# Transformer block with sparse and memory attention, convolution and gated feed-forward

A Trainium2 kernel in Tile, and a series of changes to it. Each change is traced through the code, then its result is given.

The kernel normalises the token rows, projects them, runs memory attention and sparse attention, adds a convolution branch, merges three gated branches and ends with a gated feed-forward network. The fp32 operands of most products are split into a high part by `nc.scalar` and a low part by `nc.vector` or `nc.gpsimd`, and `mm3` adds three matmuls into PSUM. The last projection and the feed-forward products use seven block products with pre-added operands in place of eight; for the gate and up products `norm_h` and `pieces` build the sums. Tiles come from pools with a fixed number of slots per tag, and large intermediates pass through DRAM tiles such as `zd`, `es` and `ad`. Tile derives the semaphores from the accesses, and `follow` adds edges that only order the schedule.

## The inputs

The reference program's inputs, by name, type and shape:

~~~text
x: float32 [1, 1024, 1024]
mem: float32 [1, 256, 1024]
norm_mix: float32 [1, 1024]
w_in: float32 [1, 1024, 5912]
nsa_qk_norm: float32 [1, 4, 64]
cmp_pos: float32 [1, 2, 32, 64]
cmp_w1: float32 [1, 2, 2048, 256]
cmp_w2: float32 [1, 2, 256, 64]
w_nsa_out: float32 [1, 512, 1024]
conv_w: float32 [1, 31, 1, 512]
conv_b: float32 [1, 512]
conv_ln_g: float32 [1, 512]
conv_ln_b: float32 [1, 512]
w_conv_out: float32 [1, 512, 1024]
norm_mem: float32 [1, 1024]
w_mem_kv: float32 [1, 1024, 1024]
mem_qk_norm: float32 [1, 2, 128]
w_mem_out: float32 [1, 512, 1024]
w_out: float32 [1, 1024, 1024]
norm_ffn: float32 [1, 1024]
w_gate: float32 [1, 1024, 2816]
w_up: float32 [1, 1024, 2816]
w_down: float32 [1, 2816, 1024]
~~~

## The kernel

This version passes the check below. Parts that the changes do not touch are left out, as marked.

~~~python
from contextlib import ExitStack
import concourse.bass as bass
import concourse.tile as tile
from concourse import mybir
from concourse.masks import make_identity
from concourse._compat import with_exitstack
F32 = mybir.dt.float32
F32R = mybir.dt.float32r
BF16 = mybir.dt.bfloat16
AF = mybir.ActivationFunctionType
OP = mybir.AluOpType
AX = mybir.AxisListType
PSUM = bass.MemoryType.PSUM
DRAM = bass.MemoryType.DRAM
P = 128
S = 1024
D = 1024
NT = S // P
KT = D // P
FF = 2816
MEM = 256
NEG = -1.0e30
BIG = 3.0e38
RMS_EPS = 1e-6
LN_EPS = 1e-5
C_Q, C_KC, C_VC, C_KV, C_G, C_A, C_AG, C_QM, C_GM = 0, 512, 640, 768, 1280, 1304, 1816, 2328, 2840
TAPS = 31
FILL, TAP = 2000000, 1000000
ORDER = mybir.DependencyInfo(mybir.DependencyClass.NoSync, mybir.DependencyReason.DATA)
N_EARLY = 12
WB, SPREAD = 6, 84
TAP_LEAD = 12
N_MAIN, N_W, N_F = 16, 3, 2
# ... lines 34 to 38 left out
):
# ... lines 40 to 43 left out
    cp = ctx.enter_context(tc.tile_pool(name="consts", bufs=1))
    slabs = ctx.enter_context(tc.tile_pool(name="slabs", bufs=N_MAIN))
    wsp = ctx.enter_context(tc.tile_pool(name="wsp", bufs=N_W))
    wfp = ctx.enter_context(tc.tile_pool(name="wfp", bufs=N_F))
    stage = ctx.enter_context(tc.tile_pool(name="stage", bufs=2))
    t4p = ctx.enter_context(tc.tile_pool(name="t4p", bufs=4))
    t2p = ctx.enter_context(tc.tile_pool(name="t2p", bufs=6))
    fstp = ctx.enter_context(tc.tile_pool(name="fstp", bufs=1))
    fzp = ctx.enter_context(tc.tile_pool(name="fzp", bufs=2))
    smp = ctx.enter_context(tc.tile_pool(name="smp", bufs=12))
    cnt = [3, 2, 2]
    psp = [ctx.enter_context(tc.tile_pool(name=f"psp{i}", bufs=c, space=PSUM)) for i, c in enumerate(cnt)]
    pfp = ctx.enter_context(tc.tile_pool(name="pfp", bufs=8 - sum(cnt), space=PSUM))
    drp = ctx.enter_context(tc.tile_pool(name="drp", bufs=1, space=DRAM))
    count = [0]
    def nm(s):
        count[0] += 1
        return f"{s}_{count[0]}"
    def slab(shape, dt=F32R):
        return slabs.tile([P] + shape, dt, tag="slab", name=nm("slab"))
    def wslab(shape, dt=F32R):
        return wsp.tile([P] + shape, dt, tag="wsl", name=nm("wsl"))
    def fslab(shape, dt=F32R):
        return wfp.tile([P] + shape, dt, tag="fsl", name=nm("fsl"))
    turn = [0, 0, 0]
    def anyslab(shape, dt=F32R):
        turn[0] += 1
        return (fslab if turn[0] % 5 in (2, 4) else wslab)(shape, dt)
    def t4(shape, dt=F32):
        return t4p.tile([P] + shape, dt, tag="t4", name=nm("t4"))
    def t2(shape, dt=F32, p=P):
        return t2p.tile([p] + shape, dt, tag="t2", name=nm("t2"))
    def small(n):
        if n > 8:
            return smp.tile([P, n], F32, tag="smw", name=nm("smw"), bufs=3)
        return smp.tile([P, n], F32, tag="sm", name=nm("sm"))
    order = [i for j in range(max(cnt)) for i, c in enumerate(cnt) if j < c]
    def bank(shape, dt=F32, p=P, at=None):
        if at is None:
            turn[1] += 1
            at = order[turn[1] % len(order)]
        return psp[at].tile([p] + shape, dt, tag=f"ps{at}", name=nm("ps"))
    def fbank(shape, dt=F32, p=P):
        return pfp.tile([p] + shape, dt, tag="pf", name=nm("pf"))
    def anybank(shape, dt=F32, p=P):
        turn[2] += 1
        j = turn[2] % 8
        return fbank(shape, dt, p) if j == 7 else bank(shape, dt, p, order[j])
    def const(shape, dt, name, p=P):
        return cp.tile([p] + shape, dt, tag=name, name=name)
    class low:
        def __init__(self, by):
            self.by = by
        def __enter__(self):
            self.was = tc.cur_priority
            tc.cur_priority = self.was + self.by
        def __exit__(self, *a):
            tc.cur_priority = self.was
    def sub(eng, o, a, b):
        eng.tensor_tensor(o, a, b, op=OP.subtract)
    def split(hi, lo, src, eng=None):
        m = nc.scalar.copy(hi, src)
        return m, (eng or nc.vector).tensor_tensor(lo, src, hi.bitcast(F32), op=OP.subtract)
    roots = []
    def recip_rms(ss, n, eps, w):
        r = small(w)
        roots.append(nc.scalar.activation(r, ss, AF.Sqrt, scale=1.0 / n, bias=eps).ins)
        q = small(w)
        nc.vector.reciprocal(q, r)
        return q
    products = []
    def mm(o, a, b, start, stop):
        m = nc.tensor.matmul(o, a, b, start=start, stop=stop)
        n = 1
        for d in o.shape[1:]:
            n *= d
        products.append((m.ins, n if a.dtype == F32R else 4 * n))
        return m
    def mm3(o, ah, al, bh, bl, start, stop):
        first = mm(o, ah, bh, start, False)
        mm(o, ah, bl, False, False)
        mm(o, al, bh, False, stop)
        return first
    warm = small(1)
    nc.vector.memset(warm, 1.0)
    nc.scalar.activation(warm, warm, AF.Sqrt)
    eye = t2([P])
    make_identity(nc, eye)
    identr = const([P], F32R, "identr")
    nc.vector.tensor_copy(identr, eye)
    ident = identr.bitcast(F32)
    ones = const([P], F32, "ones")
    nc.vector.memset(ones, 1.0 / 512)
    strip = const([768], BF16, "strip")
    nc.gpsimd.memset(strip, 0.0)
    nc.gpsimd.affine_select(strip[:, :P], strip[:, :P], pattern=[[1, P]], base=0, channel_multiplier=-1,
                            compare_op=OP.is_gt, fill=NEG)
    nc.gpsimd.affine_select(strip[:, 640:], strip[:, 640:], pattern=[[-1, P]], base=0, channel_multiplier=1,
                            compare_op=OP.is_ge, fill=NEG)
    cmask = const([NT, 64], BF16, "cmask")
    nc.gpsimd.memset(cmask, 0.0)
    nc.gpsimd.affine_select(cmask, cmask, pattern=[[P, NT], [-16, 64]], base=-31, channel_multiplier=1,
                            compare_op=OP.is_ge, fill=NEG)
    rowok = const([1], F32, "rowok")
    nc.gpsimd.memset(rowok, 1.0)
    nc.gpsimd.affine_select(rowok, rowok, pattern=[[0, 1]], base=-31, channel_multiplier=1,
                            compare_op=OP.is_ge, fill=0.0)
    spent = const([1024], F32, "spent")
    gn = spent[:, 0:256].rearrange("p (a d) -> p a d", a=4)
    gm = spent[:, 256:512].rearrange("p (a d) -> p a d", a=2)
    cw = const([4, TAPS + 3], F32, "cw")
    pos = const([2, 16], F32, "pos")
    w2s = spent[:, 512:768].rearrange("p (s j d) -> p s j d", s=2, j=2)
    gsb = spent[:, 768:960].rearrange("p (t c) -> p t c", t=NT)
    rqm = const([NT, 4], F32, "rqm")
    rqn = spent[:, 960:1024].rearrange("p (t h) -> p t h", t=NT)
    klast = const([2, P], F32R, "klast")
    vcmp = const([2, P], F32R, "vcmp")
    pd = drp.tile([2, 4, 2, 4, 32, 4, P], F32, tag="pd", name="pd")
    zd = drp.tile([3, KT, P, S], F32, tag="zd", name="zd")
    ud = drp.tile([4, P, S], F32, tag="ud", name="ud")
    od = drp.tile([4, P, S], F32, tag="od", name="od")
    md = drp.tile([4, P, 2, S], F32, tag="md", name="md")
    qraw = drp.tile([2, NT, P, 512], F32, tag="qraw", name="qraw")
    qt_m = drp.tile([NT, 4, 32, 4, P], F32, tag="qt_m", name="qt_m")
    qt_n = drp.tile([NT, 2, 2, 32, 4, P], F32, tag="qt_n", name="qt_n")
    gcol = const([2 * KT], F32, "gcol")
    def follow(m, i, why):
        tc.add_manual_dep(m.ins, i.name, ORDER, reason=why)
    his = []
    def norm_row(v, after=None):
        ss = small(1)
        m = nc.scalar.activation(t2([D], BF16), v, AF.Square, accum_out=ss)
        if after is not None:
            follow(m, after, "squares between casts")
        r = recip_rms(ss, D, RMS_EPS, 1)
        nc.vector.tensor_scalar(v, v, r, None, op0=OP.mult)
    def turn_pair(src, g0, dests, after=None):
        for kp in range(4):
            b = turned_pair([src[:, tt, :] for tt in range(2)], kp, after)
            hi, lo = dests(kp)
            for kk in range(2):
                g = gcol[:, g0 + 2 * kp + kk:g0 + 2 * kp + kk + 1]
                his.append(nc.scalar.activation(hi[:, kk], b[:, kk], AF.Copy, scale=g).ins)
                nc.vector.scalar_tensor_tensor(lo[:, kk], b[:, kk], g, hi[:, kk].bitcast(F32), op0=OP.mult,
                                               op1=OP.subtract)
    def turned_pair(js, kp, after=None, at=None):
        b = bank([2, 256], at=at)
        for kk in range(2):
            k = 2 * kp + kk
            for tt in range(2):
                m = nc.tensor.transpose(b[:, kk, tt * P:(tt + 1) * P], js[tt][:, k * P:(k + 1) * P], ident)
                if after is not None:
                    follow(m, after, "tiles by turns with products")
        return b
    XN = [[None] * 4 for _ in range(2)]
    def xn(hl, k, half, a=0, b=512):
        return XN[half][k // 2][:, hl, k % 2, a:b]
    def rows2(src, r0):
        xs = slab([2, D], F32)
        for tt in range(2):
            nc.sync.dma_start(xs[:, tt, :], src[r0 + tt * P:r0 + (tt + 1) * P, :])
        return xs
    def rows_x(tp):
        for tt in range(2):
            norm_row(xin[tp][:, tt, :], his[-1] if tp else None)
    def turn_x(tp):
        half, q = tp // 2, tp % 2
        if q == 0:
            for kp in range(4):
                XN[half][kp] = slab([2, 2, 512])
        turn_pair(xin[tp], 0, lambda kp: tuple(XN[half][kp][:, hl, :, q * 256:(q + 1) * 256] for hl in range(2)),
                  products[-1][0] if tp else None)
    def unit(src, shape, alloc=wslab, eng=None, load=False, after=None):
        if alloc is fslab:
            st = fstp.tile([P] + shape, F32, tag="fst", name=nm("fst"))
        else:
            st = stage.tile([P] + shape, F32, tag="st", name=nm("st"))
# ... lines 222 to 227 left out
    def col_unit(w, c0, n=P, alloc=wslab, eng=None, load=False):
        return unit(w[:, c0:c0 + n].rearrange("(k p) c -> p k c", p=P), [w.shape[0] // P, n], alloc, eng,
                    load)
    def row_units(w, c0, alloc=wslab, eng=None):
        return [unit(w[u * 512:(u + 1) * 512, c0:c0 + 256].rearrange("(k p) c -> p k c", p=P), [4, 256], alloc, eng)
                for u in range(2)]
    def chan_proj(w, half, act=xn, n=P, alloc=bank):
        o = alloc([512])
        for k in range(KT):
            mm3(o[:n], w[:, 0, k, :], w[:, 1, k, :], act(0, k, half), act(1, k, half), k == 0, k == KT - 1)
        return o
# ... lines 239 to 250 left out
    def wide_unit(w, c0, u, alloc=wslab):
        st = stage.tile([P, 2, 512], F32, tag="st", name=nm("st"))
# ... lines 253 to 260 left out
    def wide_rows(w, c0, u):
        return w[u * 256:(u + 1) * 256, c0:c0 + 512].rearrange("(k p) c -> p k c", p=P)
# ... lines 263 to 286 left out
    def stat_rms(stat):
        nc.scalar.activation(stat, stat, AF.Sqrt, scale=stat.shape[2] / 512.0, bias=RMS_EPS)
        nc.vector.reciprocal(stat, stat)
# ... lines 290 to 317 left out
    def gain_mul(t, g):
        a, h, d = t.shape[1:]
        nc.vector.tensor_tensor(t, t, g[:, None, None, :].to_broadcast([P, a, h, d]), op=OP.mult)
# ... lines 321 to 370 left out
    tw = drp.tile([4, 2, P, 2, 512], F32, tag="tw", name="tw")
    def out_rows(kh, dh, u):
        return wide_rows(w_out, dh * 512, 2 * kh + u)
# ... lines 374 to 385 left out
    def tap(ct, s):
        u, acc = U[ct][:, 0], U[ct][:, 1]
        if s == 0:
            return nc.vector.tensor_scalar(acc, u, cw[:, ct, 30:31], cw[:, ct, 31:32], op0=OP.mult, op1=OP.add)
        return nc.vector.scalar_tensor_tensor(acc[:, s:], u[:, :S - s], cw[:, ct, 30 - s:31 - s], acc[:, s:],
                                              op0=OP.mult, op1=OP.add)
# ... lines 392 to 408 left out
    st = stage.tile([P, KT, 24], F32, tag="st", name=nm("st"))
# ... lines 410 to 427 left out
    def compress_in(kind, c0):
# ... lines 429 to 438 left out
        AB = slab([2, 8, 2, 64], F32)
        A, B = AB[:, 0], AB[:, 1]
# ... lines 441 to 459 left out
    def compress_out(kind, hT, after=None):
# ... lines 461 to 465 left out
        if kind == 0:
# ... lines 467 to 469 left out
            kn = t2([64])
            nc.vector.scalar_tensor_tensor(kn, o, r, gn[:, 1, :], op0=OP.mult, op1=OP.mult)
            cat = t2([2, 64], F32R)
            split(cat[:, 0], cat[:, 1], kn)
            return cat
        vr = t2([2, 64], p=64)
        for g in range(2):
            nc.scalar.copy(vr[:, g, :], o[g * 64:(g + 1) * 64, :])
        split(vcmp[:64, :, 0:64], vcmp[:64, :, 64:128], vr)
        nc.scalar.copy(vcmp[64:], vcmp[:64].bitcast(F32))
    def turn_keys(cat, after):
        b = bank([P], F32R)
        follow(nc.tensor.transpose(b, cat.rearrange("p a d -> p (a d)"), identr), after, "turned behind products")
        nc.vector.tensor_copy(klast[:, :, 0:64], b.rearrange("p (g c) -> p g c", g=2).bitcast(F32))
    kin = compress_in(0, C_KC)
# ... lines 485 to 491 left out
    MN = [slab([2, 4, 256]) for _ in range(2)]
    turn_pair(xs, KT, lambda kp: tuple(MN[kp // 2][:, hl, 2 * (kp % 2):2 * (kp % 2) + 2, :] for hl in range(2)))
    def mn(hl, k, half, a, b):
        return MN[k // 4][:, hl, k % 4, a:b]
    KM = slab([2, 4, 256])
    VM = slab([2, 2, 512])
    for hp in range(2):
# ... lines 499 to 503 left out
        heads_norm(ps, kn)
        gain_mul(kn, gm[:, 1, :])
        b = bank([2, 256])
        for h in range(2):
            for tt in range(2):
                nc.tensor.transpose(b[:, h, tt * P:(tt + 1) * P], kn[:, tt, h, :], ident)
        split(KM[:, 0, 2 * hp:2 * hp + 2, :], KM[:, 1, 2 * hp:2 * hp + 2, :], b)
    for hp in range(2):
        ps = tok_proj(row_units(w_mem_kv, 512 + hp * 256), 0, mn)
        split(VM[:, 0, :, hp * 256:(hp + 1) * 256], VM[:, 1, :, hp * 256:(hp + 1) * 256], ps)
    msc, exps, stored = float(P) ** -0.5, [], []
    def mem_qload(u):
        raw = t2([2, 4, 2, 32])
        for tt in range(2):
            nc.sync.dma_start(raw[:, tt], qt_m[2 * (u % 4) + tt, :, :, :, 64 * (u // 4):64 * (u // 4) + 64].rearrange(
                "c r a (h s) -> (c r) a h s", h=2))
        return raw
    def mem_queries(raw):
        QM = t4([2, 2, 2, 4, 32], F32R)
        for tt in range(2):
            m, _ = split(QM[:, 0, tt], QM[:, 1, tt], raw[:, tt].rearrange("p a h s -> p h a s"), nc.gpsimd)
            if exps:
                follow(m, exps[-1], "queries behind the exponentials")
        return QM
    def mem_softmax(hp, tp, QM):
        pm = t4([2, 2, 256])
        mx, nb, den, rec = small(4), small(4), small(4), small(4)
        bs = []
        for tt in range(2):
            b = bank([2, 256])
            bs.append(b)
            for h in range(2):
                mm3(b[:, h, :], QM[:, 0, tt, h].rearrange("p a s -> p (a s)"), QM[:, 1, tt, h].rearrange("p a s -> p (a s)"),
                    KM[:, 0, 2 * hp + h, :], KM[:, 1, 2 * hp + h, :], True, True)
            nc.vector.tensor_reduce(mx[:, 2 * tt:2 * tt + 2], b, axis=AX.X, op=OP.max)
        nc.vector.tensor_scalar(nb, mx, -msc, None, op0=OP.mult)
        for tt in range(2):
            for h in range(2):
                j = 2 * tt + h
                exps.append(nc.scalar.activation(pm[:, tt, h, :], bs[tt][:, h, :], AF.Exp, scale=msc,
                                                 bias=nb[:, j:j + 1], accum_out=den[:, j:j + 1]).ins)
        nc.vector.reciprocal(rec, den)
        for tt in range(2):
            for h in range(2):
                j = 2 * tt + h
                nc.gpsimd.tensor_scalar(pm[:, tt, h, :], pm[:, tt, h, :], rec[:, j:j + 1], 1.0,
                                        op0=OP.mult, op1=OP.mult)
        return pm
    def mem_squares(hp, tp, pm):
        T_ = t4([2, 4, 2, 2, 32])
        for tt in range(2):
            nc.vector.transpose(T_[:, :, :, :, tt, :].rearrange("p m c h s -> p h (m c) s"),
                                pm[:, tt].rearrange("p h (b s) -> p h b s", s=32))
        for a in range(4):
            stored.append(nc.sync.dma_start(pd[hp, tp, :, :, :, a, :].rearrange("m c r x -> r (m c) x"),
                                            T_[32 * a:32 * a + 32].rearrange("p m c h t s -> p (m c) (h t s)")).ins)
    def mem_load(hp, tp):
        PT = slab([2, 2, 4, 2, 2, 32])
        nc.sync.dma_start(PT[:, 1].bitcast(F32).rearrange("p m a h t s -> p m (a h t s)"),
                          pd[hp, tp].rearrange("m c r a x -> (c r) m (a x)"))
        return PT
    def mem_out(hp, tp, PT):
        follow(nc.scalar.copy(PT[:, 0], PT[:, 1].bitcast(F32)), exps[-1],
               "parts behind the next unit's exponentials")
        for mb in range(2):
            part = nc.gpsimd.tensor_tensor(PT[:, 1, mb], PT[:, 1, mb].bitcast(F32), PT[:, 0, mb].bitcast(F32),
                                           op=OP.subtract)
        o = bank([2, 256])
# ... lines 572 to 579 left out
        om = [PT[:, hl, 0].rearrange("p a h t s -> p (a h t s)").rearrange("p (h t) -> p h t", h=2) for hl in range(2)]
        split(om[0], om[1], o)
        for hl in range(2):
            follow(nc.sync.dma_start(
                md[2 * hp:2 * hp + 2, :, hl, tp * 256:(tp + 1) * 256].rearrange("h p t -> p h t"),
                om[hl].bitcast(F32)), stored[-1], "outputs behind the squares")
        return part.ins
    def mem_attention(ws):
        raws, PT = [mem_qload(0), mem_qload(1)], {}
        QM = mem_queries(raws.pop(0))
        for u in range(8):
            if u < 6:
                raws.append(mem_qload(u + 2))
            pm = mem_softmax(u // 4, u % 4, QM)
            if u < 7:
                QM = mem_queries(raws.pop(0))
            mem_squares(u // 4, u % 4, pm)
            queries(ws, u, 1, rqn)
            if u > 1:
                part = mem_out(0 if u < 6 else 1, (u - 2) % 4, PT[u - 2])
            if u > 0:
                PT[u - 1] = mem_load((u - 1) // 4, (u - 1) % 4)
            if u == 3:
                stat_rms(rqn[:, 0:4])
            if u > 3:
                square_queries(1, u - 4, rqn, part)
        return [PT[6], mem_load(1, 3)]
    ws = [wide_unit(w_in, C_Q, u, alloc=slab if u == 3 else wslab) for u in range(4)]
    rest = mem_attention(ws)
    stat_rms(rqn[:, 4:8])
    KSW = [slab([2, S]) for _ in range(2)]
    nc.vector.tensor_copy(KSW[0][:, :, 0:64], klast[:, :, 0:64].bitcast(F32))
    def key_cols(s, t):
        if s == 1:
            return KSW[1][:, :, t * P:(t + 1) * P]
        return klast if t == NT - 1 else KSW[0][:, :, 64 + t * P:64 + (t + 1) * P]
    VSW = [slab([NT, 2, P]) for _ in range(2)]
    ws = [wide_unit(w_in, C_KV, u, alloc=t4 if u == 3 else wslab) for u in range(4)]
    def keys(t, cat):
        b = bank([2, 2, P], F32R)
        for j in range(4):
            nc.tensor.transpose(b[:, j // 2, j % 2, :], cat[:, j].rearrange("p a d -> p (a d)"), identr)
        for s in range(2):
            nc.vector.tensor_copy(key_cols(s, t), b[:, s].bitcast(F32))
# ... lines 624 to 642 left out
    with low(TAP):
        along = products[first_tap:]
        total, run, j = sum(n for _, n in along), 0, 0
        for m, n in along:
            while j < len(taps) and run * (len(taps) + TAP_LEAD) >= j * total:
                tc.add_manual_dep(tap(*taps[j]).ins, m.name, ORDER, reason="taps along the projections")
# ... lines 649 to 652 left out
    def balanced(n):
        return [n] if n <= 4 else [n - n // 2, n // 2]
    def softmax_tail(i, g, br, h0, rec, tiles):
        for h in range(2):
            c0 = (4 * g + h0 + h) * 3 + br
            nc.gpsimd.tensor_scalar(tiles[h], tiles[h], rec[:, h:h + 1], gsb[:, i, c0:c0 + 1], op0=OP.mult, op1=OP.mult)
    QS, OB, QN, PC, WT, WP, WF, anchors, behind, tails = {}, {}, {}, {}, {}, {}, {}, [], [], []
    squares, mem_in, wcasts = [], [], []
    wd = drp.tile([2 * NT, 20, 32, 4, P], F32, tag="wd", name="wd")
# ... lines 662 to 677 left out
    def load_q(i, g):
        QN[(i, g)] = t2([4, 4, 32])
        for u in range(2):
            nc.sync.dma_start(QN[(i, g)][64 * u:64 * u + 64].rearrange("p a h s -> p (a h s)"),
                              qt_n[i, g].rearrange("c r a x -> (c r) (a x)"))
    def turn_q(i, g):
        QT = stage.tile([P, 2, 4, 4, 32], F32R, tag="st", name=nm("qt"))
        split(QT[:, 0], QT[:, 1], QN[(i, g)].rearrange("p a h s -> p h a s"), nc.gpsimd)
        QS[(i, g)] = QT.rearrange("p l h a s -> p l h (a s)")
    def scores(i, g, br, hp):
# ... lines 688 to 690 left out
        QT = QS[(i, g)]
# ... lines 692 to 746 left out
        return tiles
    def turn_window(i, g, hp, nb, pt, after):
        full = min(nb, 4)
        if hp == 0:
# ... lines 751 to 760 left out
    def square_store(i, g, after):
        for T_, j0, n in WT[(i, g)]:
            for a in range(4):
                st = nc.sync.dma_start(
                    wd[2 * i + g, 4 * j0:4 * (j0 + n), :, a, :].rearrange("n k q -> k n q"),
                    T_[32 * a:32 * a + 32].rearrange("p n h q -> p n (h q)"))
                follow(st, after, "stores behind the next maxima")
                squares.append(st.ins)
    def window_load(i, g):
        full = min(i + 1, 4)
        WT[(i, g)] = slab([4, 4, 4, 32])
        for j0 in range(0, full, 2):
            square_load(WT[(i, g)][:, j0:min(j0 + 2, full)], i, g, j0)
    def square_load(o, i, g, j0):
        n = o.shape[1]
        squares.append(nc.sync.dma_start(
            o.bitcast(F32).rearrange("p j a h q -> p j (a h q)"),
            wd[2 * i + g, 4 * j0:4 * (j0 + n)].rearrange("(j b) k a q -> (b k) j (a q)", b=4)).ins)
# ... lines 779 to 884 left out
    with low(FILL):
# ... lines 886 to 888 left out
        for n_, h_ in halves:
# ... lines 890 to 895 left out
            for k in range(KT):
                first = mm3(ps, w[:, 0, k, :], w[:, 1, k, :], xn(0, k, h_), xn(1, k, h_), k == 0, k == KT - 1)
                if n_ >= N_EARLY:
                    tc.add_manual_dep(first.ins, spread[j].name, ORDER, reason="spread over the attention")
                    j += 1
            z = fzp.tile([P, 512], F32, tag="fz", name=nm("fz"))
# ... lines 902 to 904 left out
    def layer_norm(units):
        U = [slab([2, S], F32) for _ in range(4)]
        for ct in range(4):
            follow(nc.sync.dma_start(U[ct][:, 1], ud[ct]), squares[-1], "behind the last squares")
        def sum4(part):
            for a, b_ in ((0, 1), (2, 3), (0, 2)):
                i0 = U[a][:, part] if (a, b_) != (0, 2) else U[0][:, 0]
                i1 = U[b_][:, part] if (a, b_) != (0, 2) else U[2][:, 0]
                nc.vector.tensor_tensor(U[a][:, 0], i0, i1, op=OP.add)
                yield
# ... lines 915 to 928 left out
        for c in halves:
# ... lines 930 to 933 left out
            rs = t2([512])
            nc.scalar.activation(rs, pv, AF.Sqrt, scale=1.0, bias=LN_EPS)
            nc.vector.reciprocal(rs, rs)
            yield
            for ct in range(4):
                nc.vector.tensor_tensor(U[ct][:, 1, c], U[ct][:, 1, c], rs, op=OP.mult)
                if ct % 2:
                    yield
        for ct in range(4):
            nc.scalar.activation(U[ct][:, 0], U[ct][:, 1], AF.Silu, scale=cw[:, ct, 32:33], bias=cw[:, ct, 33:34])
            w = slab([2, S])
            split(w[:, 0], w[:, 1], U[ct][:, 0])
            units.append(w)
            yield
    def heads_in(k):
        w = slab([2, S])
        raw = w[:, 1].bitcast(F32)
        nc.sync.dma_start(raw, od[k])
        split(w[:, 0], w[:, 1], raw)
        return w
    def alt(dp, th):
        return acc[dp].rearrange("p d (q h c) -> p d h q c", q=2, h=2)[:, :, th]
    acc = [slab([2, S], F32) for _ in range(4)]
    MG = [[None] * 4 for _ in range(2)]
# ... lines 958 to 960 left out
    for n_, (br, wt) in enumerate(branches):
        ins = nxt
        for dp in range(4):
            w = unit(wt[0, :, dp * 256:(dp + 1) * 256].rearrange("(k p) c -> p k c", p=P), [4, 256],
# ... lines 965 to 970 left out
            for d_ in (2 * dp, 2 * dp + 1):
                for _ in range(2 if n_ else (1, 1, 1, 1, 2, 2, 3, 3)[d_]):
                    next(steps, None)
                wc = (d_ % 2) * P
                zz = t4([S])
                nc.sync.dma_start(zz, zd[br, d_])
                follow(nc.scalar.activation(zz, zz, AF.Sigmoid), exps[-1], "behind the last exponential")
                for half in range(2):
                    z = zz[:, half * 512:(half + 1) * 512]
                    ps = (anybank if n_ or dp < 2 and half else bank)([512])
                    for k in range(4):
                        i_ = ins[k]
                        mm3(ps, w[:, 0, k, wc:wc + P], w[:, 1, k, wc:wc + P],
                            i_[:, 0, half * 512:(half + 1) * 512], i_[:, 1, half * 512:(half + 1) * 512],
                            k == 0, k == 3)
                    a = acc[dp][:, d_ % 2, half * 512:(half + 1) * 512]
                    if n_ == 0:
                        nc.scalar.copy(a, ps)
                        nc.vector.tensor_tensor(a, a, z, op=OP.mult)
                    else:
                        nc.vector.tensor_tensor(z, ps, z, op=OP.mult)
                        merged = nc.gpsimd.tensor_tensor(a, a, z, op=OP.add)
                for th in range(0 if n_ < 2 else 2 if dp > 1 else 1):
                    if d_ % 2 == 0:
                        MG[th][dp] = slab([2, 2, 512])
                    m = MG[th][dp].rearrange("p l k (q c) -> p l k q c", q=2)
                    split(m[:, 0, d_ % 2], m[:, 1, d_ % 2], alt(dp, th)[:, d_ % 2])
    turn[0] += 4
    hd = drp.tile([4, P, 2, D], F32, tag="hd", name="hd")
    FH = FF // P // 2
    ad = drp.tile([FF // P, P, S], F32, tag="ad", name="ad")
    ads = drp.tile([4, FH, P, 512], F32, tag="ads", name="ads")
    def emit_act(f, half, a):
        nc.sync.dma_start(ad[f][:, half * 512:(half + 1) * 512], a)
    def left_low(f, a0, a1):
        s_ = t2([512])
        sub(nc.gpsimd, s_, a0, a1)
        nc.sync.dma_start(ads[2, f], s_)
    def left_high(f, a0, a1):
# ... lines 1010 to 1012 left out
        nc.sync.dma_start(s_[:, 1], ad[k][:, :512])
        nc.gpsimd.tensor_tensor(s_[:, 0], a1, s_[:, 0], op=OP.add)
        sub(nc.gpsimd, s_[:, 1], s_[:, 0], s_[:, 1])
        sub(nc.gpsimd, s_[:, 2], a0, s_[:, 1])
        nc.sync.dma_start(ads[0, k], s_[:, 0])
        nc.sync.dma_start(ads[1, k], s_[:, 1])
        nc.sync.dma_start(ads[3, k], s_[:, 2])
    def gate_up(f):
        return [col_unit(w, f * P, alloc=anyslab) for w in (w_gate, w_up)]
    T = [[None] * 2 for _ in range(4)]
    raw, held, last = [None, None], [[], []], []
    def sb_fz():
        return fzp.tile([P, 2, 256], F32, tag="fz", name=nm("fz"))
    js = [[None] * 2 for _ in range(4)]
    def scale_h(t):
        ss = small(1)
        nc.vector.tensor_tensor(ss, sq2[t][:, 0:1], sq2[t][:, 1:2], op=OP.add)
        r = recip_rms(ss, D, RMS_EPS, 1)
        js[t // 2][t % 2] = t4([D])
        nc.vector.scalar_tensor_tensor(js[t // 2][t % 2], H[t // 2][:, t % 2, :], r, gff, op0=OP.mult, op1=OP.mult)
    def norm_h(tp, at=(None, None)):
        half, q = tp % 2, tp // 2
# ... lines 1035 to 1039 left out
        def turned(kp):
            b = turned_pair(js[tp], kp, at=at[kp % 2])
            rows_at.append(split(XN[half][kp][:, 0, :, c], XN[half][kp][:, 1, :, c], b))
            return b
        def keep(n, j, v, c=c):
            if T[n][j] is None:
                T[n][j] = slab([2, 2, 512])
            two = split(T[n][j][:, 0, :, c], T[n][j][:, 1, :, c], v)
            if last:
                for pair_ in last:
                    for m, behind in zip(two, pair_):
                        tc.add_manual_dep(m.ins, behind.ins.name, ORDER, reason="sums' parts behind the rows'")
        if half == 0:
            raw[0] = [sb_fz() for _ in range(2)]
            raw[1] = t4([2, 2, 256]) if q else spent.rearrange("p (j k c) -> p j k c", j=2, k=2)
            for kp in range(4):
                nc.scalar.copy(raw[0][kp] if kp < 2 else raw[1][:, kp - 2], turned(kp))
            return
        if q == 1:
            rows = [turned(kp) for kp in range(4)]
            last.extend(rows_at)
            for f_ in held[0]:
                f_()
            held[0].clear()
        for j in range(2):
            r0, r1 = (rows[j], rows[j + 2]) if q == 1 else (turned(j), turned(j + 2))
            l0, l1 = raw[0][j], raw[1][:, j]
            d0, d1, d2 = (t2([2, 256]) for _ in range(3))
            sub(nc.vector, d0, r0, l0)
            sub(nc.vector, d1, r1, d0)
            eng = nc.vector if q == 1 else nc.gpsimd
            sub(eng, d2, d1, l0)
            sub(eng, l1, l1, d1)
            keep(0, j, d0)
            later = [lambda n=n, j=j, v=v: keep(n, j, v) for n, v in ((1, d1), (2, d2))]
# ... lines 1075 to 1080 left out
    gff = fstp.tile([P, D], F32, tag="fst", name="gff")
    nc.sync.dma_start(gff, norm_ffn.to_broadcast([P, D]))
    sq2 = [small(2) for _ in range(NT)]
    H = [slab([2, D], F32) for _ in range(4)]
    for tp in range(4):
        nc.sync.dma_start(H[tp], x[tp * 256:(tp + 1) * 256, :].rearrange("(a p) c -> p a c", p=P))
    units = [0]
    def out_operand(srcs, eng=None):
        ws = []
        for src in srcs:
            al = (lambda s_: fslab(s_)) if units[0] % 5 in (1, 3) else wslab
            units[0] += 1
            ws.append(unit(src, [2, 512], alloc=al, eng=eng))
        return ws
    def plain_out(kh, dh, eng=None):
        return out_operand([out_rows(kh, dh, u) for u in range(2)], eng)
    def sum_out(i, eng=None):
        return out_operand([tw[i, u] for u in range(2)], eng)
    def acc_sum(o, a_, b_, op):
        for i in range(2):
            oo, aa, bb = (alt(v[0] + i, v[1]) for v in (o, a_, b_))
            nc.vector.tensor_tensor(oo, aa, bb, op=op)
    def sum_parts(kh, th):
        ws = []
        for dp in (2 * kh, 2 * kh + 1):
            w = slab([2, 2, 512])
            wv = w.rearrange("p l k (q c) -> p l k q c", q=2)
            split(wv[:, 0], wv[:, 1], alt(dp, th))
            ws.append(w)
        return lambda hl, k, j: ws[k // 2][:, hl, k % 2, j * P:(j + 1) * P]
    def plain_part(kh, th):
        return lambda hl, k, j: MG[th][2 * kh + k // 2][:, hl, k % 2, j * P:(j + 1) * P]
    es = drp.tile([2, P, 2, 4, P], F32, tag="es", name="es")
    def halves_of(w, f):
        return w[:, f * P:(f + 1) * P].rearrange("(u k p) c -> p u k c", p=P, u=2)
    def early_sums(f):
        g, u, s12 = (t4([2, 4, P]) for _ in range(3))
        for r, w in ((g, w_gate), (u, w_up)):
            follow(nc.sync.dma_start(r, halves_of(w, f)), merged.ins, "behind the merge's last sum")
        block_sums(s12, u, g, u)
        nc.sync.dma_start(es[0], s12)
        nc.sync.dma_start(es[1], u)
    def block_sums(s12, s34, g, u):
        gp = nc.gpsimd
        gp.tensor_tensor(s12[:, 0], u[:, 0], u[:, 1], op=OP.add)
        sub(gp, s12[:, 1], s12[:, 0], g[:, 0])
        sub(gp, s34[:, 0], g[:, 0], u[:, 0])
        sub(gp, s34[:, 1], g[:, 1], s12[:, 1])
    early_sums(1)
    X = [bank([512], at=0) for _ in range(3)] + [fbank([512])]
    Y = [bank([512], at=1 + j // 2) for j in range(4)]
    def out_tile(B, j, a_, ws, start, stop):
        for k in range(4):
            w = ws[k // 2]
            for n_, (ha, hb) in enumerate(((0, 0), (0, 1), (1, 0))):
                nc.tensor.matmul(B[j], a_(ha, k, j), w[:, hb, k % 2, :], start=start and k == 0 and n_ == 0,
                                 stop=stop and k == 3 and n_ == 2, skip_group_check=True)
    def out_into(B, j, th, dh, final):
        tp, tt = 2 * (j // 2) + th, j % 2
        h = H[tp][:, tt, dh * 512:(dh + 1) * 512]
        nc.vector.tensor_tensor(h, B[j], h, op=OP.add)
        if final:
            t = 2 * tp + tt
            nc.scalar.activation(strip[:, :512], h, AF.Square, accum_out=sq2[t][:, dh:dh + 1])
    def out_product(B, a_, ws, start, intos, js_=range(4)):
        for j in js_:
            out_tile(B, j, a_, ws, start, True)
            for th, dh, final in intos:
                out_into(B, j, th, dh, final)
    out_product(X, plain_part(0, 0), plain_out(0, 0), True, [(0, 0, False)])
    out_product(Y, plain_part(1, 0), plain_out(1, 0), True, [(0, 0, True)])
    acc_sum((2, 1), (0, 1), (2, 1), OP.add)
    acc_sum((0, 1), (0, 0), (0, 1), OP.subtract)
    acc_sum((0, 0), (2, 1), (0, 0), OP.subtract)
    acc_sum((2, 0), (2, 0), (0, 0), OP.subtract)
    out_product(X, sum_parts(0, 0), sum_out(1), False, [(0, 1, False)])
    out_product(Y, sum_parts(1, 1), sum_out(0), True, [(1, 1, False)])
    out_product(X, sum_parts(0, 1), sum_out(2, nc.gpsimd), False, [(1, 1, True)])
    s4, ws3, ws4 = sum_parts(1, 0), plain_out(1, 1, nc.gpsimd), sum_out(3, nc.gpsimd)
    w0 = [col_unit(w_gate, 0)]
    turn[0] += 4
    def row_done(j, th):
        t = (2 * (j // 2) + th) * 2 + j % 2
        scale_h(t)
        if j % 2:
            nc.sync.dma_start(hd[t // 2], H[t // 2])
    for q in range(2):
        for j in (2 * q, 2 * q + 1):
            out_product(Y, s4, ws3, False, [(0, 1, True)], [j])
            row_done(j, 0)
            if q and j == 2:
                norm_h(1, (1, 0))
        if q:
            w0.append(col_unit(w_up, 0))
        for j in (2 * q, 2 * q + 1):
            out_product(X, plain_part(1, 1), ws4, False, [(1, 0, True)], [j])
            row_done(j, 1)
            if j == 0:
                norm_h(0, (1, 1))
    first = [[anybank([512]) for _ in range(2)] for _ in range(2)]
    def first_part(n_, half, q):
        a, b = q * 256, (q + 1) * 256
        w, o = w0[n_], first[half][n_]
        for k in range(KT):
            mm3(o[:, a:b], w[:, 0, k, :], w[:, 1, k, :], xn(0, k, half, a, b), xn(1, k, half, a, b), k == 0,
                k == KT - 1)
    def first_act(half):
        s_ = t2([512])
        nc.scalar.activation(s_, first[half][0], AF.Silu)
        nc.vector.tensor_tensor(s_, first[half][1], s_, op=OP.mult)
        emit_act(0, half, s_)
        return s_
# ... lines 1193 to 1198 left out
    a0 = first_act(0)
    norm_h(3, (1, 2))
    for n_ in range(2):
        first_part(n_, 1, 1)
    left_low(0, a0, first_act(1))
    def pieces(f):
        st = []
        for w in (w_gate, w_up):
            r = stage.tile([P, 2, 4, P], F32, tag="st", name=nm("st"))
            nc.sync.dma_start(r, halves_of(w, f))
            st.append(r)
        g, u = st
        if f % 2 == 0:
            A, S12, S34 = (wslab([2, 2, 4, P]) for _ in range(3))
            U = fstp.tile([P, 2, 4, P], F32R, tag="fst", name=nm("u2"))
            U = (U[:, 0], U[:, 1])
        else:
            A, S12, S34 = (al([2, 2, 4, P]) for al in (fslab, fslab, slab))
            U = tuple(fzp.tile([P, 4, P], F32R, tag="fz", name=nm("u2")) for _ in range(2))
        if f == 1:
            s12, s34 = (w[:, 1].bitcast(F32) for w in (S12, S34))
            for i, raw_ in enumerate((s12, s34)):
                nc.sync.dma_start(raw_, es[i])
        else:
            s12, s34 = t4([2, 4, P]), t4([2, 4, P])
            block_sums(s12, s34, g, u)
        early = nc.gpsimd if f == 1 else None
        split(A[:, 0], A[:, 1], g, early)
        split(S12[:, 0], S12[:, 1], s12, early)
        split(U[0], U[1], u[:, 1])
        split(S34[:, 0], S34[:, 1], s34)
        return A, S12, S34, U
    def product(w, o):
        ps = anybank([512])
        for k in range(4):
            mm3(ps, w(0, k), w(1, k), o(0, k), o(1, k), k == 0, k == 3)
        return ps
    def seven(f, A, S12, S34, U):
        def wt(t, n_):
            return lambda hl, k: t[:, hl, n_, k, :]
        def xb(half, u):
            return lambda hl, k: xn(hl, 4 * u + k, half)
        def ts(n_):
            return lambda hl, k: T[n_][k // 2][:, hl, k % 2, :]
        def plus(o, a_, b_):
            nc.vector.tensor_tensor(o, a_, b_, op=OP.add)
        p1, c11, u4, c22, c21 = (t2([512]) for _ in range(5))
        nc.scalar.copy(p1, product(wt(A, 0), xb(0, 0)))
        plus(c11, product(wt(A, 1), xb(0, 1)), p1)
        nc.scalar.activation(c11, c11, AF.Silu)
        plus(p1, product(wt(S12, 1), ts(1)), p1)
        p5 = product(wt(S12, 0), ts(0))
        plus(u4, p5, p1)
        plus(u4, product(wt(S34, 1), xb(1, 1)), u4)
        nc.scalar.activation(u4, u4, AF.Silu)
        plus(p1, product(wt(S34, 0), ts(2)), p1)
        plus(c22, p5, p1)
        nc.gpsimd.tensor_tensor(u4, u4, c22, op=OP.mult)
        emit_act(f, 1, u4)
        plus(c21, product(lambda hl, k: U[hl][:, k, :], ts(3)), p1)
        nc.gpsimd.tensor_tensor(c11, c11, c21, op=OP.mult)
        emit_act(f, 0, c11)
        (left_low if f < FH else left_high)(f, c11, u4)
# ... lines 1262 to 1269 left out
    X, Y = [[fbank([512]) if i is None else bank([512], at=i) for i in at] for at in pools]
    H = [slab([2, D], F32) for _ in range(4)]
    def ch(k):
        return chain[k // 2][:, k % 2]
    def src2():
        turn[0] += 1
        if turn[0] % 3:
            return t4([2, 512])
        return stage.tile([P, 2, 512], F32, tag="st", name=nm("st"))
    def wq(k, kh, dh):
        f = kh * FH + k
        return w_down[f * P:(f + 1) * P, cols[dh]]
    def aq(k, th, kh):
        return ad[kh * FH + k][:, cols[th]]
    def pair(dst, left, right):
        nc.sync.dma_start(dst[:, 0], left)
        nc.sync.dma_start(dst[:, 1], right)
        return dst
    def one(src):
        r = t2([512])
        nc.sync.dma_start(r, src)
        return r
    def p1(k):
        if k in (3, 5, 7, 9):
            tp = (k - 3) // 2
            nc.sync.dma_start(H[tp], hd[tp])
        return pair(src2(), aq(k, 0, 0), wq(k, 0, 0))
    def p5(k):
        c = pair(ch(k), ads[0, k], wq(k, 0, 1))
        sub(nc.vector, c[:, 1], c[:, 1], one(wq(k, 0, 0)))
        return c
    def p6(k):
        c = ch(k)
        nc.sync.dma_start(c[:, 0], ads[1, k])
        sub(nc.vector, c[:, 1], one(wq(k, 1, 1)), c[:, 1])
        return c
    def p3(k):
        return pair(src2(), ads[3, k], wq(k, 1, 1))
    def p7(k):
        c = pair(src2(), ads[2, k], wq(k, 1, 1))
        sub(nc.vector, c[:, 1], c[:, 1], one(wq(k, 0, 1)))
        return c
    def p2(k):
        return pair(src2(), aq(k, 0, 1), wq(k, 1, 0))
    def p4(k):
        c = pair(src2(), aq(k, 1, 1), wq(k, 1, 0))
        sub(nc.vector, c[:, 1], c[:, 1], ch(k)[:, 1])
        return c
    def product(B, srcs, start, last=False):
        def operand(k):
            s_ = srcs(k)
            o = anyslab([2, 2, 512])
            split(o[:, 0], o[:, 1], s_)
            return o
        def run(k, t, o):
            r = slice(t * P, (t + 1) * P)
            ah, al, bh, bl = o[:, 0, 0, r], o[:, 1, 0, r], o[:, 0, 1], o[:, 1, 1]
            for j, (a_, b_) in enumerate(((ah, bh), (ah, bl), (al, bh))):
                nc.tensor.matmul(B[t], a_, b_, start=start and k == 0 and j == 0, stop=k == FH - 1 and j == 2,
                                 skip_group_check=True)
# ... lines 1330 to 1361 left out
_INS = ["x", "mem", "norm_mix", "w_in", "nsa_qk_norm", "cmp_pos", "cmp_w1", "cmp_w2", "w_nsa_out", "conv_w", "conv_b",
        "conv_ln_g", "conv_ln_b", "w_conv_out", "norm_mem", "w_mem_kv", "mem_qk_norm", "w_mem_out", "w_out",
        "norm_ffn", "w_gate", "w_up", "w_down"]
_OUTS = [((1, 1024, 1024), "float32")]
def kernel(**inputs):
# ... lines 1367 to 1373 left out
    for name in _INS:
        a = _np.ascontiguousarray(inputs[name])
        arrays[f"in_{name}_dram"] = a
        args.append(nc.dram_tensor(f"in_{name}_dram", a.shape, _mybir.dt.from_np(a.dtype), kind="ExternalInput").ap())
    for i, (shape, dtype) in enumerate(_OUTS):
        dt = _mybir.dt.from_np(_np.dtype(dtype))
        args.append(nc.dram_tensor(f"out_{i}_dram", shape, dt, kind="ExternalOutput").ap())
# ... lines 1381 to 1385 left out
~~~

## The check

Each version is built for the chip and then run in the instruction-level simulator with its race detector on. The run must end, and the outputs must be finite and agree with the reference within bounds. A version can fail by a data race (a PSUM bank conflict among them), a semaphore race, a deadlock, NaN or inf, wrong values, a read of memory that it has not written, or a refusal by the build. The simulator fills memory that was never written with NaN and refuses most reads of bytes that still belong to an earlier tile. Tile gives a tile its slot at its first write; tiles of one tag take their slots in the order in which the code first writes them, while other ready work may be reordered; a deadlock over slots is found when the kernel is built.

## Change 1, to the kernel above

~~~diff
--- before.py
+++ after.py
@@ -1050,8 +1050,7 @@
                     for m, behind in zip(two, pair_):
                         tc.add_manual_dep(m.ins, behind.ins.name, ORDER, reason="sums' parts behind the rows'")
         if half == 0:
-            raw[0] = [sb_fz() for _ in range(2)]
-            raw[1] = t4([2, 2, 256]) if q else spent.rearrange("p (j k c) -> p j k c", j=2, k=2)
+            raw[0], raw[1] = [sb_fz() for _ in range(2)], t4([2, 2, 256])
             for kp in range(4):
                 nc.scalar.copy(raw[0][kp] if kp < 2 else raw[1][:, kp - 2], turned(kp))
             return
~~~

The change gives `raw[1]` a fresh `t4` tile in both rounds of `norm_h`, where the first round used the storage of `spent`. Two things are to be checked: whether the four `t4` slots can serve `early_sums`, `js` and both `raw[1]` tiles in first-write order without a cycle of waits, and whether each `raw[1]` tile keeps its slot until its last reader, including those in `held[1]`, has run.

`t4p` has `bufs=4`, and the first writes are `g`, `u`, `s12`, `js[0][0]`, `js[0][1]`, `js[1][0]`, first `raw[1]`, `js[1][1]`, `js[2][0]`, `js[2][1]`, `js[3][0]`, `js[3][1]`, second `raw[1]`. `g`, `u` and `s12` end with `block_sums` and the stores to `es`, and their slots serve `js[0][1]`, `js[1][0]` and the first `raw[1]`. `norm_h(0, (1, 1))` turns `js[0]`, which frees slots for `js[1][1]` and `js[2][0]`; `norm_h(1, (1, 0))` turns `js[1]` for `js[2][1]` and `js[3][0]`. With the first `raw[1]` still held, `js[3][1]` waits for the transposes of `js[2]`. These need no later `t4` tile and free two slots, one for it and one for the second `raw[1]`. The chain has no circle.

`l0, l1 = raw[0][j], raw[1][:, j]` binds views of the tiles current at that call. Tile releases a tile behind all its accessors, so the reads run by `for f_ in held[0] + held[1][j::2]:` still hold the first tile. The second `t4([2, 2, 256])` is another tile in another slot, and the copies for `tp == 2` leave the first one alone.

Verdict: it passes the check.

Result: the version passed the check.

## Change 2, to the kernel above

~~~diff
--- before.py
+++ after.py
@@ -1116,7 +1116,7 @@
     def early_sums(f):
         g, u, s12 = (t4([2, 4, P]) for _ in range(3))
         for r, w in ((g, w_gate), (u, w_up)):
-            follow(nc.sync.dma_start(r, halves_of(w, f)), merged.ins, "behind the merge's last sum")
+            nc.sync.dma_start(r, halves_of(w, f))
         block_sums(s12, u, g, u)
         nc.sync.dma_start(es[0], s12)
         nc.sync.dma_start(es[1], u)
~~~

The change removes the ordering edge that placed the two loads in `early_sums` behind `merged`, the merge's last sum. Two things are to be checked: whether the `t4` slots of `g`, `u` and `s12` can follow those of `zz` without a cycle of waits on the `nc.sync` queue, and whether the remaining dependencies order the loads, `block_sums` and the traffic through `es`.

The merge loop takes one `t4` tile `zz` per `d_`, and `g`, `u`, `s12` come next under that tag with `bufs=4`. With `d_` 4 to 7 in the slots, `g` waits for the readers of `d_` 4, `u` for those of 5 and `s12` for those of 6. Those readers are the sigmoid, the product with `ps` and the sum into `a`. The load for `d_` 7 is a first write under the same tag and stands ahead of `g`. The products for 4 and 5 use the `w` of `dp == 2`, loaded ahead of `g` in the code. None of them reads `g`, `u` or `s12`, and Tile allocates slots from the free pool while it orders, so a load waiting on `nc.sync` blocks nothing that its slot needs.

`ORDER` is a `NoSync` edge, and `merged` writes `a`, which `early_sums` never touches; the loads read the inputs `w_gate` and `w_up`. `block_sums` reads `g` and `u`, so it waits for both loads. It adds `u[:, 0]` and `u[:, 1]` before it overwrites `u`. The stores read `s12` and `u`, and `nc.sync.dma_start(raw_, es[i])` reads the tile `es`. Each step is held by data.

Verdict: it passes the check.

Result: the version passed the check.

## Change 3, to the kernel above

~~~diff
--- before.py
+++ after.py
@@ -1222,9 +1222,8 @@
         else:
             s12, s34 = t4([2, 4, P]), t4([2, 4, P])
             block_sums(s12, s34, g, u)
-        early = nc.gpsimd if f == 1 else None
-        split(A[:, 0], A[:, 1], g, early)
-        split(S12[:, 0], S12[:, 1], s12, early)
+        split(A[:, 0], A[:, 1], g)
+        split(S12[:, 0], S12[:, 1], s12)
         split(U[0], U[1], u[:, 1])
         split(S34[:, 0], S34[:, 1], s34)
         return A, S12, S34, U
~~~

The change removes `early`, so that the low parts of `A` and `S12` for `f == 1` are subtracted on `nc.vector` instead of `nc.gpsimd`. Two things are to be checked: whether `nc.vector` can wait for the inputs and slots of `A` and `S12` without holding back work that these need, and whether the subtraction into `S12[:, 1]` is right where `s12` is the same storage.

`split` writes the high part by `nc.scalar.copy(hi, src)` and only then the low part. For `f == 1` the first write of `A` is that copy into `A[:, 0]`, and the first write of `S12` is `nc.sync.dma_start(raw_, es[i])`. Slots are given at first writes, so both subtractions find their slot already held, and the move to `nc.vector` changes no slot order. Their inputs are `g`, loaded by `nc.sync`, `es[0]`, summed by `nc.gpsimd` in `early_sums`, and the two high parts from `nc.scalar`. None of these reads a result of the two subtractions, so `nc.vector` waits only for work that does not wait for them.

`s12` is `S12[:, 1].bitcast(F32)`, with the same 4-byte elements at the same addresses as the output. The subtraction reads `S12[:, 0]`, so it waits for the copy, which has then read all of `s12`. The Trainium skill's page "VectorE: DVE Perf Modes" gives `tensor_tensor` no mode with two ports on one tensor. It streams in one pass, and each element is read before its own address is written.

Verdict: it passes the check.

Result: the version passed the check.

## Change 4, to the kernel above

~~~diff
--- before.py
+++ after.py
@@ -527,7 +527,7 @@
         return QM
     def mem_softmax(hp, tp, QM):
         pm = t4([2, 2, 256])
-        mx, nb, den, rec = small(4), small(4), small(4), small(4)
+        nb, den, rec = small(4), small(4), small(4)
         bs = []
         for tt in range(2):
             b = bank([2, 256])
@@ -535,19 +535,17 @@
             for h in range(2):
                 mm3(b[:, h, :], QM[:, 0, tt, h].rearrange("p a s -> p (a s)"), QM[:, 1, tt, h].rearrange("p a s -> p (a s)"),
                     KM[:, 0, 2 * hp + h, :], KM[:, 1, 2 * hp + h, :], True, True)
-            nc.vector.tensor_reduce(mx[:, 2 * tt:2 * tt + 2], b, axis=AX.X, op=OP.max)
-        nc.vector.tensor_scalar(nb, mx, -msc, None, op0=OP.mult)
+            nc.vector.tensor_reduce(nb[:, 2 * tt:2 * tt + 2], b, axis=AX.X, op=OP.max, negate=True)
         for tt in range(2):
             for h in range(2):
                 j = 2 * tt + h
-                exps.append(nc.scalar.activation(pm[:, tt, h, :], bs[tt][:, h, :], AF.Exp, scale=msc,
+                exps.append(nc.scalar.activation(pm[:, tt, h, :], bs[tt][:, h, :], AF.Exp, scale=1.0,
                                                  bias=nb[:, j:j + 1], accum_out=den[:, j:j + 1]).ins)
         nc.vector.reciprocal(rec, den)
         for tt in range(2):
             for h in range(2):
                 j = 2 * tt + h
-                nc.gpsimd.tensor_scalar(pm[:, tt, h, :], pm[:, tt, h, :], rec[:, j:j + 1], 1.0,
-                                        op0=OP.mult, op1=OP.mult)
+                nc.scalar.activation(pm[:, tt, h, :], pm[:, tt, h, :], AF.Copy, scale=rec[:, j:j + 1])
         return pm
     def mem_squares(hp, tp, pm):
         T_ = t4([2, 4, 2, 2, 32])
~~~

The change has `tensor_reduce` write negated maxima into `nb`, runs the exponential with `scale=1.0` in place of `msc`, and moves the multiplication by `rec` to `nc.scalar`. Two things are to be checked: whether `scale=1.0` with `nb` as bias gives the exponents that the reference softmax takes, and whether the in-place `AF.Copy` on `pm` fits the order that the edges to `exps[-1]` impose.

`msc` is `float(P) ** -0.5`, about 0.0884. The kernel above writes `nb` as `-msc` times the maximum and runs `AF.Exp` with `scale=msc`, so a score that lies d below its row's maximum gets exp(-0.0884 d). `QM` is the plain split of the loaded queries, and the diff leaves `QM` and `KM` as they were, so the matmuls still deliver unscaled scores. In the changed code `tensor_reduce` puts the negated raw maximum into `nb`, and `scale=1.0` gives exp(-d). Every exponent is 11.3 times as large: at d = 11.3 the term falls from 0.37 to 0.000012. `den` sums the same terms, so the rows still add to one and stay finite, but the weights are those of a much sharper softmax.

The four `AF.Copy` instructions multiply `pm` in place on `nc.scalar`. They need `rec`, which needs `den` from the four exponentials ahead of them. The edges place later copies behind `exps[-1]`, an exponential that waits for none of them, and `mem_squares` reads `pm` afterwards. That place holds; the memory attention is wrong.

Verdict: it gives wrong values.

Result: the version gave wrong values.

~~~text
output 0 (1, 1024, 1024): relative error 5.111e-02 (under 2e-2 is asked for); farthest at (0, 323, 478): 38.59431457519531 for 130.94232177734375
~~~
